# Projection matmuls accumulate all three split products in one 256-column PSUM tile, with simpler evacuation and padded SBUF layout

A Trainium2 kernel in Tile, reviewed for correctness before it was run.

## The reference

~~~python
import math
import jax, jax.numpy as jnp
from jax import lax
import numpy as np
D_MODEL = 2048
BATCH = 1
SEQ = 256
DEPTH = 2
N_MIXERS = 2
N_HEADS = 16
HEAD_DIM = D_MODEL // N_HEADS
DILATED_GROUPS = ((128, 1), (512, 4), (2048, 16))
N_GROUPS = len(DILATED_GROUPS)
D_FF = 5632
CONV_W = 3
NORM_EPS = 1e-5
ALIBI_MAX = 8.0
NEG_INF = -1e30
kernel_name = "hybrid_shortconv_dilated_alibi_encoder"
def alibi_slopes(n_heads):
    return jnp.asarray(2.0 ** (-ALIBI_MAX * np.arange(1, n_heads + 1) / n_heads), dtype=jnp.float32)
def rmsnorm(x, g):
    xf = x.astype(jnp.float32)
    y = xf * lax.rsqrt(jnp.mean(xf * xf, axis=-1, keepdims=True) + NORM_EPS)
    return (y * g.astype(jnp.float32)).astype(x.dtype)
def dwconv3(u, w, b):
    up = jnp.pad(u, ((0, 0), (1, 1), (0, 0)))
    return up[:, :-2] * w[0] + up[:, 1:-1] * w[1] + up[:, 2:] * w[2] + b
def short_conv_mixer(h, w_in, conv_w, conv_b, w_out):
    z = h @ w_in
    u, gate_b, gate_c = jnp.split(z, 3, axis=-1)
    y = gate_b * dwconv3(gate_c * u, conv_w, conv_b)
    return y @ w_out
def to_strided(x, d):
    B, S = x.shape[:2]
    rest = x.shape[2:]
    y = x.reshape((B, S // d, d) + rest)
    y = jnp.swapaxes(y, 1, 2)
    return y.reshape((B * d, S // d) + rest)
def from_strided(y, d, B):
    N, L = y.shape[:2]
    rest = y.shape[2:]
    z = y.reshape((B, d, L) + rest)
    z = jnp.swapaxes(z, 1, 2)
    return z.reshape((B, L * d) + rest)
def banded_attention(q, k, v, slopes, dil, half):
    N, L, H, Dh = q.shape
    blk = half
    nb = -(-L // blk)
    Lp = nb * blk
    qb = jnp.pad(q, ((0, 0), (0, Lp - L), (0, 0), (0, 0))).reshape(N, nb, blk, H, Dh)
    kp = jnp.pad(k, ((0, 0), (blk, Lp - L + blk), (0, 0), (0, 0))).reshape(N, nb + 2, blk, H, Dh)
    vp = jnp.pad(v, ((0, 0), (blk, Lp - L + blk), (0, 0), (0, 0))).reshape(N, nb + 2, blk, H, Dh)
    kw = jnp.concatenate([kp[:, :-2], kp[:, 1:-1], kp[:, 2:]], axis=2)
    vw = jnp.concatenate([vp[:, :-2], vp[:, 1:-1], vp[:, 2:]], axis=2)
    qi = jnp.arange(Lp).reshape(nb, blk)
    kj = jnp.arange(nb)[:, None] * blk + jnp.arange(3 * blk)[None, :] - blk
    delta = jnp.abs(kj[:, None, :] - qi[:, :, None])
    valid = (delta <= half) & ((kj >= 0) & (kj < L))[:, None, :]
    s = jnp.einsum('nbqhd,nbkhd->nbhqk', qb, kw).astype(jnp.float32) * (Dh ** -0.5)
    bias = -slopes[None, :, None, None] * (dil * delta).astype(jnp.float32)[:, None, :, :]
    s = jnp.where(valid[:, None, :, :][None], s + bias[None], NEG_INF)
    m = jnp.max(s, axis=-1, keepdims=True)
    p = jnp.exp(s - m)
    den = jnp.sum(p, axis=-1)
    o = jnp.einsum('nbhqk,nbkhd->nbqhd', p, vw.astype(jnp.float32))
    den_t = jnp.swapaxes(den, 2, 3)
    o = o / den_t[..., None]
    lse = jnp.swapaxes(m[..., 0], 2, 3) + jnp.log(den_t)
    return o.reshape(N, Lp, H, Dh)[:, :L], lse.reshape(N, Lp, H)[:, :L]
def dilated_attention_mixer(h, w_qkv, w_out):
    B, S, D = h.shape
    qkv = (h @ w_qkv).reshape(B, S, N_GROUPS, 3, N_HEADS, HEAD_DIM)
    slopes = alibi_slopes(N_HEADS)
    outs, lses = [], []
    for g, (window, dil) in enumerate(DILATED_GROUPS):
        half = (window // 2) // dil
        q = to_strided(qkv[:, :, g, 0], dil)
        k = to_strided(qkv[:, :, g, 1], dil)
        v = to_strided(qkv[:, :, g, 2], dil)
        o, lse = banded_attention(q, k, v, slopes, dil, half)
        outs.append(from_strided(o, dil, B))
        lses.append(from_strided(lse, dil, B))
    wts = jax.nn.softmax(jnp.stack(lses, axis=0), axis=0)
    o = jnp.sum(wts[..., None] * jnp.stack(outs, axis=0), axis=0)
    return o.reshape(B, S, D).astype(h.dtype) @ w_out
def conv_ffn(h, w_up, conv_w, conv_b, w_down):
    u = dwconv3(h @ w_up, conv_w, conv_b)
    a, b = jnp.split(u, 2, axis=-1)
    return (jax.nn.silu(a) * b) @ w_down
def setup_inputs(seed: int = 0) -> dict:
    key = jax.random.key(seed)
    ks = jax.random.split(key, 16)
    D, F = D_MODEL, D_FF
    n_a = (DEPTH + N_MIXERS - 1) // N_MIXERS
    n_b = DEPTH // N_MIXERS
    nrm = lambda k, shape, s: jax.random.normal(k, shape, jnp.float32) * s
    return {
        "x": nrm(ks[0], (BATCH, SEQ, D), 1.0),
        "mix_norm_g": 1.0 + nrm(ks[1], (DEPTH, D), 0.02),
        "ffn_norm_g": 1.0 + nrm(ks[2], (DEPTH, D), 0.02),
        "final_norm_g": 1.0 + nrm(ks[3], (D,), 0.02),
        "sc_w_in": nrm(ks[4], (n_a, D, 3 * D), D ** -0.5),
        "sc_conv_w": nrm(ks[5], (n_a, CONV_W, D), CONV_W ** -0.5),
        "sc_conv_b": nrm(ks[6], (n_a, D), 0.01),
        "sc_w_out": nrm(ks[7], (n_a, D, D), D ** -0.5),
        "attn_w_qkv": nrm(ks[8], (n_b, D, N_GROUPS * 3 * N_HEADS * HEAD_DIM), D ** -0.5),
        "attn_w_out": nrm(ks[9], (n_b, N_HEADS * HEAD_DIM, D), (N_HEADS * HEAD_DIM) ** -0.5),
        "ffn_w_up": nrm(ks[10], (DEPTH, D, 2 * F), D ** -0.5),
        "ffn_conv_w": nrm(ks[11], (DEPTH, CONV_W, 2 * F), CONV_W ** -0.5),
        "ffn_conv_b": nrm(ks[12], (DEPTH, 2 * F), 0.01),
        "ffn_w_down": nrm(ks[13], (DEPTH, F, D), F ** -0.5),
    }
def reference(x, mix_norm_g, ffn_norm_g, final_norm_g, sc_w_in, sc_conv_w, sc_conv_b, sc_w_out,
              attn_w_qkv, attn_w_out, ffn_w_up, ffn_conv_w, ffn_conv_b, ffn_w_down):
    for i in range(DEPTH):
        h = rmsnorm(x, mix_norm_g[i])
        j = i // N_MIXERS
        if i % N_MIXERS == 0:
            x = x + short_conv_mixer(h, sc_w_in[j], sc_conv_w[j], sc_conv_b[j], sc_w_out[j])
        else:
            x = x + dilated_attention_mixer(h, attn_w_qkv[j], attn_w_out[j])
        h = rmsnorm(x, ffn_norm_g[i])
        x = x + conv_ffn(h, ffn_w_up[i], ffn_conv_w[i], ffn_conv_b[i], ffn_w_down[i])
    return rmsnorm(x, final_norm_g)
_drawn_inputs = setup_inputs
def setup_inputs(seed=0):
    import zlib
    import numpy as np
    out = dict(_drawn_inputs(seed))
    spreads = {}
    factors = {'ffn_norm_g': 3.462, 'final_norm_g': 2.944, 'sc_conv_b': 6.7, 'ffn_conv_b': 7.172}
    for name, (base, spread) in spreads.items():
        noise = np.random.default_rng([zlib.crc32(name.encode()), seed]).standard_normal(out[name].shape)
        drawn = base * np.exp(spread * noise) if base else spread * noise
        out[name] = __import__('jax').numpy.asarray(drawn.astype(out[name].dtype))
    for name, factor in factors.items():
        out[name] = (out[name] * factor).astype(out[name].dtype)
    return out
~~~

## The kernel before

This version passed the check below.

~~~python
from collections import deque
from contextlib import ExitStack
import numpy as np
import concourse.bass as bass
import concourse.tile as tile
from concourse import mybir
from concourse._compat import with_exitstack
F32 = mybir.dt.float32
F32R = mybir.dt.float32r
AF = mybir.ActivationFunctionType
ALU = mybir.AluOpType
AX = mybir.AxisListType
P = 128
T = 256
D = 2048
KT = D // P
FF = 5632
NF = FF // P
CH = 11
NCH = NF // CH
H = 16
G = 3
EPS = 1e-5
ALIBI_MAX = 8.0
SLOPES = [float(v) for v in (2.0 ** (-ALIBI_MAX * np.arange(1, H + 1) / H)).astype(np.float32)]
RAW = 4
QSCALE = float(P) ** -0.5
@with_exitstack
def encoder_kernel(ctx: ExitStack, tc: tile.TileContext, xT, gs, scw, fcw, dist, w_first, w_in, w_so, w_v, w_qk, w_ao, w_up, w_dn, out):
    nc = tc.nc
    pe, dve, act = nc.tensor, nc.vector, nc.scalar
    cp = ctx.enter_context(tc.tile_pool(name="const", bufs=1))
    wp = ctx.enter_context(tc.tile_pool(name="weights", bufs=1))
    tp = ctx.enter_context(tc.tile_pool(name="temps", bufs=2))
    pp = ctx.enter_context(tc.tile_pool(name="psum", bufs=4, space=bass.MemoryType.PSUM))
    x = cp.tile([P, KT, T], F32, name="x")
    h = cp.tile([P, KT, 2 * T], F32R, name="h")
    g_sb = cp.tile([P, 5, KT], F32, name="g_sb")
    scw_sb = cp.tile([P, KT, 4], F32, name="scw_sb")
    fcw_sb = cp.tile([P, 2, 2 * NF, 4], F32, name="fcw_sb")
    ones = cp.tile([P, P], F32, name="ones")
    ident = cp.tile([P, P], F32, name="ident")
    acc = cp.tile([P, T], F32, name="acc")
    rr = cp.tile([P, T], F32, name="rr")
    eps = cp.tile([P, 2], F32, name="eps")
    rc = cp.tile([P, 2], F32, name="rc")
    dve.memset(ones, 1.0)
    dve.memset(eps, EPS)
    act.activation(rc, eps, AF.Sqrt)
    nc.sync.dma_start(g_sb, gs)
    nc.gpsimd.memset(ident, 0.0)
    nc.gpsimd.affine_select(
        out=ident, in_=ident, compare_op=ALU.not_equal, fill=1.0, base=0, pattern=[[-1, P]], channel_multiplier=1
    )
    def f32(ap):
        return ap.bitcast(F32)
    def split(hi, lo, src):
        ins = act.copy(hi, src)
        dve.tensor_sub(lo, src, f32(hi))
        return ins
    def load_w(src, n):
        raw = wp.tile([P, KT, P], F32, name="raw", tag="raw", bufs=RAW)
        nc.sync.dma_start(raw[:, :n, :], src)
        parts = []
        for k0 in range(0, n, 8):
            m = min(8, n - k0)
            w2 = wp.tile([P, 2, 8, P], F32R, name="w2", tag="w2", bufs=4)
            split(w2[:, 0, :m, :], w2[:, 1, :m, :], raw[:, k0 : k0 + m, :])
            parts += [(w2, k) for k in range(m)]
        return parts
    def mm1(ps, w, a, start, stop):
        pe.matmul(ps, w[:, 0, :], a, start=start, stop=False)
        return pe.matmul(ps[:, :T], w[:, 1, :], a[:, :T], start=False, stop=stop)
    def mm(ps, parts, a, ks):
        n = len(parts)
        ks = list(ks)
        while ks:
            w2 = parts[ks[0]][0]
            now = [k for k in ks if parts[k][0] is w2]
            ks = ks[len(now) :]
            for k in now:
                pe.matmul(ps, w2[:, 0, parts[k][1], :], a[:, k, :], start=k == 0, stop=False)
            for k in now:
                ins = pe.matmul(ps[:, :T], w2[:, 1, parts[k][1], :], a[:, k, :T], start=False, stop=k == n - 1)
        return ins
    def new_ps():
        return pp.tile([P, 2 * T], F32, name="ps", tag="ps", bufs=4)
    def gathered(ps, tag):
        tmp = tp.tile([P, T], F32, name="tmp", tag="tmp")
        act.copy(tmp, ps[:, T:])
        e = tp.tile([P, T], F32, name="e", tag=tag)
        dve.tensor_add(e, ps[:, :T], tmp)
        return e
    def scaled(ps, tag, r, e=None):
        g = gathered(ps, tag)
        if e is None:
            e = g
        dve.tensor_mul(e, g, r)
        return e
    def conv(c, e, w):
        act.activation(c, e, AF.Identity, bias=w[:, 3:4], scale=w[:, 1:2])
        dve.scalar_tensor_tensor(c[:, 1:], e[:, : T - 1], w[:, 0:1], c[:, 1:], op0=ALU.mult, op1=ALU.add)
        dve.scalar_tensor_tensor(c[:, : T - 1], e[:, 1:], w[:, 2:3], c[:, : T - 1], op0=ALU.mult, op1=ALU.add)
    def times_g(j, norm, halves):
        g = g_sb[:, norm, j : j + 1]
        hi, lo, s = h[:, j, :T], h[:, j, T:], x[:, j, :]
        if halves:
            hi, lo = (v.rearrange("p (i m) -> p i m", i=2) for v in (hi, lo))
            s = s.rearrange("p (m i) -> p i m", i=2)
        act.mul(hi, s, g)
        dve.scalar_tensor_tensor(lo, s, g, f32(hi), op0=ALU.mult, op1=ALU.subtract)
    def squares(j):
        if j == 0:
            act.square(acc, x[:, j, :])
        else:
            sq = tp.tile([P, T], F32, name="sq", tag="sq")
            act.square(sq, x[:, j, :])
            dve.tensor_add(acc, acc, sq)
    def ready(j, norm, halves):
        times_g(j, norm, halves)
        squares(j)
    def newton(r, v, t, whole=True):
        dve.tensor_mul(t, r, r)
        dve.tensor_mul(t, t, v)
        dve.tensor_scalar(t, t, -0.5, 1.5, op0=ALU.mult, op1=ALU.add)
        if whole:
            dve.tensor_mul(r, r, t)
    def rms():
        ps = pp.tile([P, 2 * T], F32, name="stat", tag="s", bufs=2)
        pe.matmul(ps[:, :T], ones, acc, start=True, stop=True)
        v = tp.tile([P, T], F32, name="v", tag="tmp")
        dve.tensor_scalar(v, ps[:, :T], 1.0 / D, EPS, op0=ALU.mult, op1=ALU.add)
        sd = tp.tile([P, T], F32, name="sd", tag="sq")
        act.activation(sd, v, AF.Sqrt)
        dve.reciprocal(rr, sd)
        newton(rr, v, tp.tile([P, T], F32, name="t", tag="sq"))
    def add_to_x(ps, j):
        e = gathered(ps, "e0")
        dve.tensor_add(x[:, j, :], x[:, j, :], e)
    def short_conv():
        with tc.tile_pool(name="sc", bufs=1) as sp:
            y = sp.tile([P, KT, 2 * T], F32R, name="y")
            def gate(j, es):
                u, c, b = es
                dve.tensor_mul(u, u, c)
                cv = sp.tile([P, T], F32, name="cv", tag="cv", bufs=2)
                conv(cv, u, scw_sb[:, j, :])
                dve.tensor_mul(b, b, cv)
                split(y[:, j, :T], y[:, j, T:], b)
            pss = [new_ps() for _ in range(3)]
            k0 = 0
            for n in (1, 1, 2, 2, 3, 3, 2, 1, 1):
                ks = slice(k0, k0 + n)
                nc.sync.dma_start(x[:, ks, :], xT[:, ks, :])
                raw = sp.tile([P, 3, 3 * P], F32, name="raw3", tag="raw3", bufs=3)
                nc.sync.dma_start(raw[:, :n, :], w_first[:, ks, :])
                for k in range(k0, k0 + n):
                    times_g(k, 0, False)
                w2 = sp.tile([P, 2, 3, 3 * P], F32R, name="w2s", tag="w2s", bufs=2)
                ins = split(w2[:, 0, :n, :], w2[:, 1, :n, :], raw[:, :n, :])
                for part in range(3):
                    for k in range(k0, k0 + n):
                        w = w2[:, :, k - k0, part * P : (part + 1) * P]
                        mm1(pss[part], w, h[:, k, :], k == 0, k == KT - 1)
                k0 += n
            nc.sync.dma_start(scw_sb, scw)
            for j in range(1, KT):
                es = []
                for part in range(3):
                    w = load_w(w_in[3 * j + part - 3], KT)
                    if j == 1 and part == 0:
                        first = [gathered(ps, f"e{part}") for part, ps in enumerate(pss)]
                        with tc.issue_after(ins.ins):
                            for k in range(KT):
                                squares(k)
                    ps = new_ps()
                    ins = mm(ps, w, h, range(KT))
                    if j == 1 and part == 1:
                        with tc.issue_after(ins.ins):
                            rms()
                        for e in first:
                            dve.tensor_mul(e, e, rr)
                        gate(0, first)
                        nc.sync.dma_start(fcw_sb, fcw)
                    if j == 1 and part == 0:
                        es.append(gathered(ps, "e0"))
                        continue
                    if j == 1 and part == 1:
                        dve.tensor_mul(es[0], es[0], rr)
                    es.append(scaled(ps, f"e{part}", rr))
                gate(j, es)
            for j in range(KT):
                w = load_w(w_so[j], KT)
                ps = new_ps()
                mm(ps, w, y, range(KT))
                add_to_x(ps, j)
                ready(j, 1, False)
    def last(ps, parts, a, j):
        xj = x[:, j, :]
        for k in range(CH):
            w2, i = parts[k]
            pe.matmul(ps[:, :T], w2[:, 0, i, :], a[:, k, T:], start=k == 0, stop=False)
            pe.matmul(ps[:, :T], w2[:, 1, i, :], a[:, k, :T], start=False, stop=False)
            pe.matmul(ps[:, :T], w2[:, 0, i, :], a[:, k, :T], start=False, stop=k == CH - 1)
        dve.tensor_add(xj, xj, ps[:, :T])
        if j < KT - 1:
            squares(j)
            act.mul(xj, xj, g_sb[:, 4, j : j + 1])
            return
        sq = tp.tile([P, T], F32, name="sq", tag="sq")
        act.square(sq, xj)
        st = pp.tile([P, 2 * T], F32, name="stat", tag="s", bufs=2)
        for n, src in enumerate((acc, sq)):
            for i in range(2):
                pe.matmul(
                    st[:, i : i + 1], src[:, i * P : (i + 1) * P], ones[:, 0:1], start=n == 0 and i == 0, stop=n == 1 and i == 1
                )
        dve.tensor_scalar_mul(xj, xj, g_sb[:, 4, j : j + 1])
        v = tp.tile([P, 2], F32, name="v", tag="m")
        dve.tensor_scalar(v, st[:, :2], 1.0 / D, EPS, op0=ALU.mult, op1=ALU.add)
        act.activation(rc, st[:, :2], AF.Sqrt, bias=eps[:, 0:1], scale=1.0 / D)
        dve.reciprocal(rc, rc)
        t = tp.tile([P, 2], F32, name="t", tag="den")
        newton(rc, v, t, False)
        dg = tp.tile([P, T], F32, name="dg", tag="e0")
        for i in range(2):
            dve.tensor_scalar(
                dg[:, i * P : (i + 1) * P], ident, rc[:, i : i + 1], t[:, i : i + 1], op0=ALU.mult, op1=ALU.mult
            )
        rb = pp.tile([P, 2 * T], F32, name="rb", tag="s", bufs=2)
        pe.matmul(rb[:, :T], ones, dg, start=True, stop=True)
        k0 = 0
        for n in (1, 2, 3, 4, 4, 2):
            ks = slice(k0, k0 + n)
            dve.tensor_mul(x[:, ks, :], x[:, ks, :], rb[:, :T].rearrange("p (a t) -> p a t", a=1).broadcast_to((P, n, T)))
            nc.sync.dma_start(out[:, ks, :], x[:, ks, :])
            k0 += n
    def ffn(l, nxt, halves):
        with tc.tile_pool(name=f"ff{l}", bufs=1) as sp:
            def up(c):
                a = sp.tile([P, CH, 2 * T], F32R, name="a", tag="a", bufs=2)
                for i in range(CH):
                    f = c * CH + i
                    cs = []
                    for part in range(2):
                        w = load_w(w_up[l, 2 * f + part], KT)
                        ps = new_ps()
                        mm(ps, w, h, range(KT))
                        if f == 0 and part == 0:
                            rms()
                        e = scaled(ps, f"e{part}", rr)
                        cv = sp.tile([P, T], F32, name="cv", tag=f"cv{part}", bufs=2)
                        conv(cv, e, fcw_sb[:, l, part * NF + f, :])
                        if part == 0:
                            act.activation(cv, cv, AF.Silu)
                        cs.append(cv)
                    dve.tensor_mul(cs[0], cs[0], cs[1])
                    split(a[:, i, :T], a[:, i, T:], cs[0])
                return a
            def down(c, a):
                for j in range(KT):
                    w = load_w(w_dn[l, c, j], CH)
                    ps = new_ps()
                    if c == NCH - 1 and nxt == 4:
                        last(ps, w, a, j)
                        continue
                    mm(ps, w, a, range(CH))
                    add_to_x(ps, j)
                    if c == NCH - 1:
                        ready(j, nxt, halves)
            a = up(0)
            for c in range(1, NCH):
                b = up(c)
                down(c - 1, a)
                a = b
            if nxt == 4:
                warm = tp.tile([P, 2], F32, name="warm", tag="den")
                act.activation(warm, f32(a[:, CH - 1, :2]), AF.Sqrt, bias=eps[:, 0:1], scale=0.0)
            down(NCH - 1, a)
    def attention():
        with tc.tile_pool(name="att", bufs=1) as sp:
            o = sp.tile([P, H, 2 * T], F32R, name="o")
            ds = sp.tile([P, 2, 2 * T], F32, name="ds")
            act.dma_start(ds, dist)
            rp = sp.tile([P, T], F32, name="rp")
            rq = sp.tile([P, T], F32, name="rq")
            vs = {}
            heads = {}
            tasks = deque()
            def norms():
                rms()
                dve.tensor_copy(rp.rearrange("p (i m) -> p i m", i=2), rr.rearrange("p (m i) -> p i m", i=2))
                dve.tensor_scalar_mul(rq, rp, QSCALE)
                for i in range(2):
                    ps = pp.tile([P, 2 * T], F32, name="stat", tag="s", bufs=2)
                    pe.transpose(ps[:, :P], rp[:, i * P : (i + 1) * P], ident)
                    dve.tensor_copy(rc[:, i : i + 1], ps[:, 0:1])
            def v_unit(hp, g):
                first = hp == 0 and g == 0
                if g == 0:
                    v = sp.tile([P, 2, 2, T], F32R, name="v", tag="v0", bufs=2)
                else:
                    v = sp.tile([P, 2, T], F32, name="v", tag=f"v{g}", bufs=2)
                ps = [new_ps(), new_ps()]
                for k0 in range(0, KT, 8):
                    raw = wp.tile([P, 8, T], F32, name="rawv", tag="raw", bufs=RAW)
                    nc.sync.dma_start(raw, w_v[3 * hp + g, :, k0 * T : (k0 + 8) * T])
                    for k1 in range(k0, k0 + 8, 4):
                        w2 = wp.tile([P, 4, 2, T], F32R, name="w2v", tag="w2", bufs=4)
                        split(w2[:, :, 0, :], w2[:, :, 1, :], raw[:, k1 - k0 : k1 - k0 + 4, :])
                        for k in range(k1, k1 + 4):
                            for i in range(2):
                                pe.matmul(ps[i], h[:, k, i * P : (i + 1) * P], w2[:, k - k1, :, :], start=k == 0, stop=False)
                        for k in range(k1, k1 + 4):
                            for i in range(2):
                                pe.matmul(
                                    ps[i][:, :T], h[:, k, T + i * P : T + (i + 1) * P], w2[:, k - k1, 0, :],
                                    start=False, stop=k == KT - 1,
                                )
                if first:
                    norms()
                for i in range(2):
                    tmp = tp.tile([P, T], F32, name="tmp", tag="tmp")
                    act.mul(tmp, ps[i][:, T:], rc[:, i : i + 1])
                    e = tp.tile([P, T], F32, name="e", tag="e0") if g == 0 else v[:, i, :]
                    dve.scalar_tensor_tensor(e, ps[i][:, :T], rc[:, i : i + 1], tmp, op0=ALU.mult, op1=ALU.add)
                    if g == 0:
                        split(v[:, i, 0, :], v[:, i, 1, :], e)
                vs[hp, g] = v
            def qk_unit(hd, g, part):
                w = load_w(w_qk[(hd * G + g) * 2 + part], KT)
                ps = new_ps()
                mm(ps, w, h, range(KT))
                r = rp if part else rq
                if g == 0:
                    e = scaled(ps, "e1", r)
                    t = sp.tile([P, 2 * T], F32R, name="qk", tag=f"qk{part}", bufs=2)
                    split(t[:, :T], t[:, T:], e)
                else:
                    t = sp.tile([P, T], F32, name="qkf", tag=f"qkf{part}", bufs=3)
                    scaled(ps, "e1", r, t)
                heads[hd, g, part] = t
            def mm3(out, l, lc, r, rc_, start, stop):
                lh, ll = l[:, lc], l[:, lc.start + T : lc.stop + T]
                rh, rl = r[:, rc_], r[:, rc_.start + T : rc_.stop + T]
                pe.matmul(out, lh, rh, start=start, stop=False)
                pe.matmul(out, lh, rl, start=False, stop=False)
                pe.matmul(out, ll, rh, start=False, stop=stop)
            def scores(hd, g):
                q, k = heads.pop((hd, g, 0)), heads.pop((hd, g, 1))
                if g == 0:
                    heads[hd] = [pp.tile([P, 2 * T], F32, name="s", tag="s", bufs=2) for _ in range(2)]
                for i in range(2):
                    s = heads[hd][i]
                    c = slice(i * P, (i + 1) * P)
                    if g == 0:
                        mm3(s[:, :T], q, c, k, slice(0, T), True, True)
                    else:
                        pe.matmul(s[:, T + (g - 1) * P : T + g * P], q[:, c], k[:, c], start=True, stop=True)
            def softmax(hd, i):
                s = heads[hd][i]
                b = sp.tile([P, 2 * T], F32, name="b", tag="b", bufs=2)
                dve.scalar_tensor_tensor(b, ds[:, i, :], -SLOPES[hd], s, op0=ALU.mult, op1=ALU.add)
                m = tp.tile([P, 1], F32, name="m", tag="m")
                dve.tensor_reduce(m, b, axis=AX.X, op=ALU.max, negate=True)
                den = tp.tile([P, 1], F32, name="den", tag="den")
                act.activation(b, b, AF.Exp, bias=m, accum_out=den)
                inv = tp.tile([P, 1], F32, name="inv", tag="inv")
                dve.reciprocal(inv, den)
                dve.tensor_scalar_mul(b, b, inv)
                heads[hd, "p", i] = b
            def transposes(hd, i):
                b = heads.pop((hd, "p", i))
                pt = pp.tile([P, 4, P], F32, name="pt", tag="pt", bufs=1)
                for n in range(4):
                    pe.transpose(pt[:, n, :], b[:, n * P : (n + 1) * P], ident)
                if i == 0:
                    heads[hd, "t"] = (
                        sp.tile([P, 2, 2, T], F32R, name="pT", tag="pT", bufs=1),
                        sp.tile([P, 2, T], F32, name="pF", tag="pF", bufs=1),
                    )
                t, tf = heads[hd, "t"]
                c = slice(i * P, (i + 1) * P)
                split(t[:, 0, :, c], t[:, 1, :, c], pt[:, 0:2, :])
                act.copy(tf[:, :, c], pt[:, 2:4, :])
            def pv(hd):
                t, tf = heads.pop((hd, "t"))
                c = slice((hd % 2) * P, (hd % 2 + 1) * P)
                ot = pp.tile([P, T], F32, name="ot", tag="ot", bufs=1)
                v = vs[hd // 2, 0]
                for j in range(2):
                    for vi, ti in ((0, 0), (0, 1), (1, 0)):
                        pe.matmul(ot, v[:, j, vi, c], t[:, ti, j, :], start=j == vi == ti == 0, stop=False)
                for g in (1, 2):
                    v = vs[hd // 2, g]
                    for i in range(2):
                        q = slice(i * P, (i + 1) * P)
                        pe.matmul(ot[:, q], v[:, i, c], tf[:, g - 1, q], start=False, stop=g == 2 and i == 1)
                hi, lo = (o[:, hd, z : z + T].rearrange("p (m i) -> p i m", i=2) for z in (0, T))
                src = ot.rearrange("p (i m) -> p i m", i=2)
                act.copy(hi, src)
                dve.tensor_sub(lo, src, f32(hi))
            def step(n=1):
                for _ in range(n):
                    if tasks:
                        tasks.popleft()()
            for hp in range(H // 2):
                for g in range(G):
                    v_unit(hp, g)
                    step()
                for hd in (2 * hp, 2 * hp + 1):
                    for g in range(G):
                        qk_unit(hd, g, 0)
                        step()
                        qk_unit(hd, g, 1)
                        step()
                        tasks.append(lambda hd=hd, g=g: scores(hd, g))
                    tasks.append(lambda hd=hd: (softmax(hd, 0), softmax(hd, 1)))
                    tasks.append(lambda hd=hd: transposes(hd, 0))
                    tasks.append(lambda hd=hd: transposes(hd, 1))
                    tasks.append(lambda hd=hd: pv(hd))
            first = []
            for j in range(2):
                w = load_w(w_ao[j], KT)
                ps = new_ps()
                mm(ps, w, o, range(KT - 1))
                step(3)
                first.append((ps, w))
            while tasks:
                step()
            for j in range(KT):
                if j < 2:
                    ps, w = first[j]
                    mm(ps, w, o, range(KT - 1, KT))
                else:
                    w = load_w(w_ao[j], KT)
                    ps = new_ps()
                    mm(ps, w, o, range(KT))
                add_to_x(ps, j)
                ready(j, 3, False)
    short_conv()
    ffn(0, 2, True)
    attention()
    ffn(1, 4, False)
def distances():
    big = np.float32(1e33)
    r = np.arange(P)
    out = np.full((P, 2, 2 * T), big, np.float32)
    for i in range(2):
        tq = (2 * r + i)[:, None]
        tk = np.concatenate([2 * r, 2 * r + 1])[None, :]
        d = np.abs(tq - tk)
        out[:, i, :T] = np.where(d <= 64, d, big)
        tk = (2 * r + i)[None, :]
        d = np.abs(tq - tk)
        for n, (dil, half) in enumerate(((4, 64), (16, 64))):
            out[:, i, T + n * P : T + (n + 1) * P] = np.where((d % dil == 0) & (d // dil <= half), d, big)
    return out
def kernel(x, mix_norm_g, ffn_norm_g, final_norm_g, sc_w_in, sc_conv_w, sc_conv_b, sc_w_out,
           attn_w_qkv, attn_w_out, ffn_w_up, ffn_conv_w, ffn_conv_b, ffn_w_down):
    import concourse.bacc as bacc
    from concourse.bass_utils import run_bass_kernel_spmd
    def arr(a):
        return np.asarray(a)
    def con(a):
        return np.ascontiguousarray(a)
    def tiles(w):
        w = arr(w)
        *b, k, n = w.shape
        w = w.reshape(*b, k // P, P, n // P, P)
        nb = len(b)
        w = w.transpose(*range(nb), nb + 2, nb + 1, nb, nb + 3)
        return w.reshape(*b, n // P, P, k // P * P)
    def vec(v):
        v = arr(v)
        v = v.reshape(*v.shape[:-1], v.shape[-1] // P, P)
        return np.moveaxis(v, -1, 0)
    xT = con(arr(x)[0].T.reshape(KT, P, T).transpose(1, 0, 2))
    gs = con(np.stack(
        [vec(arr(mix_norm_g)[0]), vec(arr(ffn_norm_g)[0]), vec(arr(mix_norm_g)[1]), vec(arr(ffn_norm_g)[1]), vec(final_norm_g)],
        axis=1))
    scw = con(np.concatenate([vec(arr(sc_conv_w)[0]), vec(sc_conv_b)], axis=1).transpose(0, 2, 1))
    fcw = con(np.concatenate([vec(ffn_conv_w), vec(ffn_conv_b)[:, :, None, :]], axis=2).transpose(0, 1, 3, 2))
    w_in = tiles(arr(sc_w_in)[0]).reshape(3, KT, P, KT * P)
    w_in = con(w_in[[0, 2, 1]].transpose(1, 0, 2, 3)).reshape(3 * KT, P, KT * P)
    w_first = con(w_in[:3].reshape(3, P, KT, P).transpose(1, 2, 0, 3)).reshape(P, KT, 3 * P)
    w_so = con(tiles(arr(sc_w_out)[0]))
    qkv = arr(attn_w_qkv)[0].reshape(KT, P, G, 3, H, P)
    w_qk = con(qkv[:, :, :, :2].transpose(4, 2, 3, 1, 0, 5)).reshape(H * G * 2, P, KT * P)
    w_v = con(qkv[:, :, :, 2].reshape(KT, P, G, H // 2, 2 * P).transpose(3, 2, 1, 0, 4)).reshape(H // 2 * G, P, KT * 2 * P)
    w_ao = con(tiles(arr(attn_w_out)[0]))
    w_up = tiles(ffn_w_up).reshape(2, 2, NF, P, KT * P)
    w_up = con(w_up.transpose(0, 2, 1, 3, 4)).reshape(2, 2 * NF, P, KT * P)
    w_dn = arr(ffn_w_down).reshape(2, NCH, CH, P, KT, P)
    w_dn = con(w_dn.transpose(0, 1, 4, 3, 2, 5)).reshape(2, NCH, KT, P, CH * P)
    named = dict(xT=xT, gs=gs, scw=scw, fcw=fcw, dist=distances(), w_first=w_first, w_in=w_in[3:], w_so=w_so, w_v=w_v, w_qk=w_qk,
                 w_ao=w_ao, w_up=w_up, w_dn=w_dn)
    nc = bacc.Bacc("TRN2", target_bir_lowering=False, num_devices=1)
    arrays, args = {}, {}
    for name, a in named.items():
        arrays[f"in_{name}"] = a
        args[name] = nc.dram_tensor(f"in_{name}", a.shape, mybir.dt.from_np(a.dtype), kind="ExternalInput").ap()
    args["out"] = nc.dram_tensor("out_y", (P, KT, T), F32, kind="ExternalOutput").ap()
    with tile.TileContext(nc) as tc:
        encoder_kernel(tc, **args)
    r = run_bass_kernel_spmd(nc, [arrays], core_ids=[0])
    y = np.asarray(r.results[0]["out_y"])
    return con(y.transpose(1, 0, 2).reshape(D, T).T)[None]
~~~

## The change

The change sends every hi/lo product of a split-float32 matmul into one `[P, T]` PSUM tile. The products hi·hi, hi·lo and lo·hi now add up in the accumulator, where before two halves of a `[P, 2 * T]` tile were summed afterwards. The `gathered` step and its extra ScalarE copy and VectorE add disappear, so `scaled`, `add_to_x` and the value projection read PSUM directly. Small constants move ahead of `x` and a few padding tiles shift the SBUF layout.

~~~diff
--- before.py
+++ after.py
@@ -23,8 +23,9 @@
 EPS = 1e-5
 ALIBI_MAX = 8.0
 SLOPES = [float(v) for v in (2.0 ** (-ALIBI_MAX * np.arange(1, H + 1) / H)).astype(np.float32)]
 RAW = 4
+TPAD = 16
 QSCALE = float(P) ** -0.5
 @with_exitstack
 def encoder_kernel(ctx: ExitStack, tc: tile.TileContext, xT, gs, scw, fcw, dist, w_first, w_in, w_so, w_v, w_qk, w_ao, w_up, w_dn, out):
     nc = tc.nc
@@ -32,19 +33,21 @@
     cp = ctx.enter_context(tc.tile_pool(name="const", bufs=1))
     wp = ctx.enter_context(tc.tile_pool(name="weights", bufs=1))
     tp = ctx.enter_context(tc.tile_pool(name="temps", bufs=2))
     pp = ctx.enter_context(tc.tile_pool(name="psum", bufs=4, space=bass.MemoryType.PSUM))
+    g_sb = cp.tile([P, 5, KT], F32, name="g_sb")
+    eps = cp.tile([P, 2], F32, name="eps")
+    rc = cp.tile([P, 2], F32, name="rc")
+    cp.tile([P, 16], F32, name="pad0")
     x = cp.tile([P, KT, T], F32, name="x")
     h = cp.tile([P, KT, 2 * T], F32R, name="h")
-    g_sb = cp.tile([P, 5, KT], F32, name="g_sb")
     scw_sb = cp.tile([P, KT, 4], F32, name="scw_sb")
     fcw_sb = cp.tile([P, 2, 2 * NF, 4], F32, name="fcw_sb")
     ones = cp.tile([P, P], F32, name="ones")
     ident = cp.tile([P, P], F32, name="ident")
     acc = cp.tile([P, T], F32, name="acc")
     rr = cp.tile([P, T], F32, name="rr")
-    eps = cp.tile([P, 2], F32, name="eps")
-    rc = cp.tile([P, 2], F32, name="rc")
+    cp.tile([P, 48], F32, name="pad1")
     dve.memset(ones, 1.0)
     dve.memset(eps, EPS)
     act.activation(rc, eps, AF.Sqrt)
     nc.sync.dma_start(g_sb, gs)
@@ -68,35 +71,32 @@
             split(w2[:, 0, :m, :], w2[:, 1, :m, :], raw[:, k0 : k0 + m, :])
             parts += [(w2, k) for k in range(m)]
         return parts
     def mm1(ps, w, a, start, stop):
-        pe.matmul(ps, w[:, 0, :], a, start=start, stop=False)
-        return pe.matmul(ps[:, :T], w[:, 1, :], a[:, :T], start=False, stop=stop)
+        pe.matmul(ps, w[:, 0, :], a[:, :T], start=start, stop=False)
+        pe.matmul(ps, w[:, 0, :], a[:, T:], start=False, stop=False)
+        return pe.matmul(ps, w[:, 1, :], a[:, :T], start=False, stop=stop)
     def mm(ps, parts, a, ks):
         n = len(parts)
         ks = list(ks)
         while ks:
             w2 = parts[ks[0]][0]
             now = [k for k in ks if parts[k][0] is w2]
             ks = ks[len(now) :]
             for k in now:
-                pe.matmul(ps, w2[:, 0, parts[k][1], :], a[:, k, :], start=k == 0, stop=False)
+                pe.matmul(ps, w2[:, 0, parts[k][1], :], a[:, k, :T], start=k == 0, stop=False)
             for k in now:
-                ins = pe.matmul(ps[:, :T], w2[:, 1, parts[k][1], :], a[:, k, :T], start=False, stop=k == n - 1)
+                pe.matmul(ps, w2[:, 0, parts[k][1], :], a[:, k, T:], start=False, stop=False)
+            for k in now:
+                ins = pe.matmul(ps, w2[:, 1, parts[k][1], :], a[:, k, :T], start=False, stop=k == n - 1)
         return ins
+    tp.tile([P, TPAD], F32, name="padt", tag="padt", bufs=1)
     def new_ps():
-        return pp.tile([P, 2 * T], F32, name="ps", tag="ps", bufs=4)
-    def gathered(ps, tag):
-        tmp = tp.tile([P, T], F32, name="tmp", tag="tmp")
-        act.copy(tmp, ps[:, T:])
-        e = tp.tile([P, T], F32, name="e", tag=tag)
-        dve.tensor_add(e, ps[:, :T], tmp)
-        return e
+        return pp.tile([P, T], F32, name="ps", tag="ps", bufs=4)
     def scaled(ps, tag, r, e=None):
-        g = gathered(ps, tag)
         if e is None:
-            e = g
-        dve.tensor_mul(e, g, r)
+            e = tp.tile([P, T], F32, name="e", tag=tag)
+        dve.tensor_mul(e, ps, r)
         return e
     def conv(c, e, w):
         act.activation(c, e, AF.Identity, bias=w[:, 3:4], scale=w[:, 1:2])
         dve.scalar_tensor_tensor(c[:, 1:], e[:, : T - 1], w[:, 0:1], c[:, 1:], op0=ALU.mult, op1=ALU.add)
@@ -134,10 +134,9 @@
         act.activation(sd, v, AF.Sqrt)
         dve.reciprocal(rr, sd)
         newton(rr, v, tp.tile([P, T], F32, name="t", tag="sq"))
     def add_to_x(ps, j):
-        e = gathered(ps, "e0")
-        dve.tensor_add(x[:, j, :], x[:, j, :], e)
+        dve.tensor_add(x[:, j, :], x[:, j, :], ps)
     def short_conv():
         with tc.tile_pool(name="sc", bufs=1) as sp:
             y = sp.tile([P, KT, 2 * T], F32R, name="y")
             def gate(j, es):
@@ -168,9 +167,13 @@
                 es = []
                 for part in range(3):
                     w = load_w(w_in[3 * j + part - 3], KT)
                     if j == 1 and part == 0:
-                        first = [gathered(ps, f"e{part}") for part, ps in enumerate(pss)]
+                        first = []
+                        for part, ps in enumerate(pss):
+                            e = tp.tile([P, T], F32, name="e", tag=f"e{part}")
+                            act.copy(e, ps)
+                            first.append(e)
                         with tc.issue_after(ins.ins):
                             for k in range(KT):
                                 squares(k)
                     ps = new_ps()
@@ -182,9 +185,11 @@
                             dve.tensor_mul(e, e, rr)
                         gate(0, first)
                         nc.sync.dma_start(fcw_sb, fcw)
                     if j == 1 and part == 0:
-                        es.append(gathered(ps, "e0"))
+                        e = tp.tile([P, T], F32, name="e", tag="e0")
+                        act.copy(e, ps)
+                        es.append(e)
                         continue
                     if j == 1 and part == 1:
                         dve.tensor_mul(es[0], es[0], rr)
                     es.append(scaled(ps, f"e{part}", rr))
@@ -196,14 +201,10 @@
                 add_to_x(ps, j)
                 ready(j, 1, False)
     def last(ps, parts, a, j):
         xj = x[:, j, :]
-        for k in range(CH):
-            w2, i = parts[k]
-            pe.matmul(ps[:, :T], w2[:, 0, i, :], a[:, k, T:], start=k == 0, stop=False)
-            pe.matmul(ps[:, :T], w2[:, 1, i, :], a[:, k, :T], start=False, stop=False)
-            pe.matmul(ps[:, :T], w2[:, 0, i, :], a[:, k, :T], start=False, stop=k == CH - 1)
-        dve.tensor_add(xj, xj, ps[:, :T])
+        mm(ps, parts, a, range(CH))
+        dve.tensor_add(xj, xj, ps)
         if j < KT - 1:
             squares(j)
             act.mul(xj, xj, g_sb[:, 4, j : j + 1])
             return
@@ -307,24 +308,25 @@
                     nc.sync.dma_start(raw, w_v[3 * hp + g, :, k0 * T : (k0 + 8) * T])
                     for k1 in range(k0, k0 + 8, 4):
                         w2 = wp.tile([P, 4, 2, T], F32R, name="w2v", tag="w2", bufs=4)
                         split(w2[:, :, 0, :], w2[:, :, 1, :], raw[:, k1 - k0 : k1 - k0 + 4, :])
-                        for k in range(k1, k1 + 4):
-                            for i in range(2):
-                                pe.matmul(ps[i], h[:, k, i * P : (i + 1) * P], w2[:, k - k1, :, :], start=k == 0, stop=False)
+                        for z in range(2):
+                            for k in range(k1, k1 + 4):
+                                for i in range(2):
+                                    pe.matmul(
+                                        ps[i], h[:, k, i * P : (i + 1) * P], w2[:, k - k1, z, :], start=k == z == 0, stop=False
+                                    )
                         for k in range(k1, k1 + 4):
                             for i in range(2):
                                 pe.matmul(
-                                    ps[i][:, :T], h[:, k, T + i * P : T + (i + 1) * P], w2[:, k - k1, 0, :],
+                                    ps[i], h[:, k, T + i * P : T + (i + 1) * P], w2[:, k - k1, 0, :],
                                     start=False, stop=k == KT - 1,
                                 )
                 if first:
                     norms()
                 for i in range(2):
-                    tmp = tp.tile([P, T], F32, name="tmp", tag="tmp")
-                    act.mul(tmp, ps[i][:, T:], rc[:, i : i + 1])
                     e = tp.tile([P, T], F32, name="e", tag="e0") if g == 0 else v[:, i, :]
-                    dve.scalar_tensor_tensor(e, ps[i][:, :T], rc[:, i : i + 1], tmp, op0=ALU.mult, op1=ALU.add)
+                    act.mul(e, ps[i], rc[:, i : i + 1])
                     if g == 0:
                         split(v[:, i, 0, :], v[:, i, 1, :], e)
                 vs[hp, g] = v
             def qk_unit(hd, g, part):
~~~

## The check

The check is the build for the chip, then a run in the instruction-level simulator with its race detector on. The run must end, and the outputs must be finite and agree with the reference within bounds. The ways it can end:

A. it passes
B. a data race: two accesses to the same memory (SBUF, PSUM or DRAM) that nothing orders, a PSUM bank conflict among them
C. a semaphore race: a wait that different increments can meet, or an increment or clear that is not ordered with a wait and can change what the wait sees
D. deadlock or hang: instructions wait on each other for ever, whether the build finds the cycle, the simulator stops, or the run times out
E. NaN or inf turns up in an output or on the way
F. wrong values: finite, but they differ from the reference by more than the check allows
G. a read of memory that was never written or still holds another tile's data, or an access out of bounds
H. the build refuses the kernel: no space, an operand or instruction that the hardware rules do not allow, or a check of the builder such as low-precision accumulation
I. the chip stops the program with an error

## The review, before the run

**Least trusted place: the first trips of `short_conv` at j = 1.** The old code saved the first three projections with a list comprehension, `[gathered(ps, f"e{part}") for part, ps in enumerate(pss)]`. Its `part` and `ps` were local to the comprehension. The new code is a plain statement, `for part, ps in enumerate(pss):`, inside `for part in range(3):`. It rebinds the outer `part`.

Trace j = 1, first trip:
- `load_w` runs with part = 0, so the weights are right.
- The inner loop ends and leaves part = 2.
- `ps = new_ps()` repairs `ps`, but nothing repairs `part`.
- After `mm`, `if j == 1 and part == 1` is false.
- `if j == 1 and part == 0` is also false, so the branch that saves the raw result and does `continue` never runs.
- Control reaches `es.append(scaled(ps, f"e{part}", rr))`, which issues `dve.tensor_mul(e, ps, rr)` with tag `e2`.

At that point `rr` has no writer. Its only writers are in `rms()`: `dve.reciprocal(rr, sd)` and then the Newton step. The first call to `rms()` comes on the next trip, where the range iterator sets part = 1. Program order is read first, write later, so dependency tracking only makes the later write wait for the read. `rr` is in the `bufs=1` const pool, with no earlier occupant, so the bytes were never written.

If the read were let through, `es[0]` would be NaN. The later `dve.tensor_mul(es[0], es[0], rr)` keeps it NaN, and `gate(1, es)` would put it in `y[:, 1, :]`, then in every row of `x`. If the read were let through, the same fault could therefore be reported as NaN. The root event is the read of unwritten `rr`.

The rest of that trip would survive. `es` still gets three entries. Tag `e2` serves `first[2]`, `es[0]` and `es[2]` from two slots, and `first[2]` is released after `gate(0, first)`, before `es[2]` is needed. No slot deadlock follows.

**PSUM.** Tags `ps` 4, `s` 2, `pt` 1 and `ot` 1 make 8 banks with each tile padded to a bank. Smaller `ps` tiles do not share banks, so one group's start cannot clear another's bits.

**Accumulation flags.** `mm` starts only on k = 0 of the hi·hi pass and stops on the last lo·hi matmul. Chunks of 8+8 and 8+3 are handled by `now`. The attention output split into `range(KT - 1)` and `range(KT - 1, KT)` has one start. In `v_unit`, `start=k == z == 0` is true only for k = z = 0. `mm1` is consistent.

**Shapes.** `a[:, k, :T]`, `a[:, k, T:]` and `w2[:, k - k1, z, :]` are all 256 columns into `[P, T]`. Safe.

**VectorE PSUM operands.** `dve.tensor_add(x[:, j, :], x[:, j, :], ps)` and `dve.tensor_mul(e, ps, r)` each take one PSUM input. Safe under the Trainium skill's "PSUM — Partial Sum Buffer", which allows at most one tensor input from PSUM.

**SBUF space.** With 32-byte rounding, const is about 55.9 KB, weights 65.5 KB, temps 10.5 KB and attention 79.9 KB. That is 211,840 bytes per partition against about 212,992. The pads add 320 bytes and still fit. `pad0`, `pad1` and `padt` are never accessed.

**Numerics.** The same three products are summed in fp32, and only the order changes. Safe.

**Ordering.** Every new evacuation goes through tracked tiles. `issue_after(ins.ins)` still receives an instruction from `split` or `mm`.

A 2%, B 1%, C 1%, D 4%, E 22%, F 2%, G 61%, H 6%, I 1%.

Forecast: G

## The result

The version read memory that it had not written, or went out of bounds.

~~~text
RuntimeError: Attempt to read data for sbuf tensor rr_78 (id: 16) accessed memory that's uninitialized
~~~

## The repair

A later version passed the same check. Against the failing version:

~~~diff
--- before.py
+++ after.py
@@ -36,8 +36,7 @@
     pp = ctx.enter_context(tc.tile_pool(name="psum", bufs=4, space=bass.MemoryType.PSUM))
     g_sb = cp.tile([P, 5, KT], F32, name="g_sb")
     eps = cp.tile([P, 2], F32, name="eps")
-    rc = cp.tile([P, 2], F32, name="rc")
-    cp.tile([P, 16], F32, name="pad0")
+    rc = cp.tile([P, 24], F32, name="rc")
     x = cp.tile([P, KT, T], F32, name="x")
     h = cp.tile([P, KT, 2 * T], F32R, name="h")
     scw_sb = cp.tile([P, KT, 4], F32, name="scw_sb")
@@ -45,11 +44,10 @@
     ones = cp.tile([P, P], F32, name="ones")
     ident = cp.tile([P, P], F32, name="ident")
     acc = cp.tile([P, T], F32, name="acc")
-    rr = cp.tile([P, T], F32, name="rr")
-    cp.tile([P, 48], F32, name="pad1")
+    rr = cp.tile([P, T + 48], F32, name="rr")[:, :T]
     dve.memset(ones, 1.0)
     dve.memset(eps, EPS)
-    act.activation(rc, eps, AF.Sqrt)
+    act.activation(rc[:, :2], eps, AF.Sqrt)
     nc.sync.dma_start(g_sb, gs)
     nc.gpsimd.memset(ident, 0.0)
     nc.gpsimd.affine_select(
@@ -91,7 +89,7 @@
         return ins
     tp.tile([P, TPAD], F32, name="padt", tag="padt", bufs=1)
     def new_ps():
-        return pp.tile([P, T], F32, name="ps", tag="ps", bufs=4)
+        return pp.tile([P, 2 * T], F32, name="ps", tag="ps", bufs=4)[:, :T]
     def scaled(ps, tag, r, e=None):
         if e is None:
             e = tp.tile([P, T], F32, name="e", tag=tag)
@@ -169,9 +167,9 @@
                     w = load_w(w_in[3 * j + part - 3], KT)
                     if j == 1 and part == 0:
                         first = []
-                        for part, ps in enumerate(pss):
-                            e = tp.tile([P, T], F32, name="e", tag=f"e{part}")
-                            act.copy(e, ps)
+                        for i in range(3):
+                            e = tp.tile([P, T], F32, name="e", tag=f"e{i}")
+                            act.copy(e, pss[i])
                             first.append(e)
                         with tc.issue_after(ins.ins):
                             for k in range(KT):
@@ -219,10 +217,10 @@
         dve.tensor_scalar_mul(xj, xj, g_sb[:, 4, j : j + 1])
         v = tp.tile([P, 2], F32, name="v", tag="m")
         dve.tensor_scalar(v, st[:, :2], 1.0 / D, EPS, op0=ALU.mult, op1=ALU.add)
-        act.activation(rc, st[:, :2], AF.Sqrt, bias=eps[:, 0:1], scale=1.0 / D)
-        dve.reciprocal(rc, rc)
+        act.activation(rc[:, :2], st[:, :2], AF.Sqrt, bias=eps[:, 0:1], scale=1.0 / D)
+        dve.reciprocal(rc[:, :2], rc[:, :2])
         t = tp.tile([P, 2], F32, name="t", tag="den")
-        newton(rc, v, t, False)
+        newton(rc[:, :2], v, t, False)
         dg = tp.tile([P, T], F32, name="dg", tag="e0")
         for i in range(2):
             dve.tensor_scalar(
~~~

## Which parts matter

Each of these was run through the same check:

- only the part of the repair at lines 39 to 40 (from `rc = cp.tile([P, 2], F32, name="rc")`) of the failing version: was refused by the build ("AssertionError: activation free size mismatch: AP[0] has 24 elements per partition, AP[1] has 2 elements per partition /   line 506, in kernel: encoder_kernel(tc, **args) /   line 51, in encoder_kernel: act.activation(rc, eps, AF.Sqrt)")
- only the part of the repair at lines 48 to 52 (from `rr = cp.tile([P, T], F32, name="rr")`) of the failing version: read memory that it had not written, or went out of bounds, as before
- only the part of the repair at lines 94 to 94 (from `return pp.tile([P, T], F32, name="ps", tag="ps", bufs=4)`) of the failing version: read memory that it had not written, or went out of bounds, as before
- only the part of the repair at lines 172 to 174 (from `for part, ps in enumerate(pss):`) of the failing version: passed the check
- only the part of the repair at lines 222 to 225 (from `act.activation(rc, st[:, :2], AF.Sqrt, bias=eps[:, 0:1], scale=1.0 / D`) of the failing version: read memory that it had not written, or went out of bounds, as before

## Why

The fault is a loop variable that overwrites another of the same name. In the failing version, inside `for part in range(3):`, the block for `j == 1 and part == 0` runs `for part, ps in enumerate(pss):`. `pss` has three entries, so this loop leaves `part` at 2. The version before used a list comprehension there, whose `part` and `ps` stayed local to it.

The order of events at j = 1, on the first trip of the `part` loop, is as follows.

- `load_w(w_in[3 * j + part - 3], KT)` runs while `part` is still 0, so the weights are the right ones.
- The inner loop copies the three PSUM results to `first` and leaves `part` at 2.
- `ps = new_ps()` gives `ps` a new value, so the overwriting of `ps` does no harm. `mm` then fills it.
- `if j == 1 and part == 1` is false, so `rms()` is not called on this trip. That call also belongs to the next trip in the intended order.
- The second `if j == 1 and part == 0` is now false as well. The branch with `act.copy(e, ps)` and `continue` is skipped.
- Control falls through to `es.append(scaled(ps, f"e{part}", rr))`, which issues `dve.tensor_mul(e, ps, r)` with `r` bound to `rr`.

The only writers of `rr` are inside `rms()`, first `dve.reciprocal(rr, sd)` and then `newton`. The first `rms()` call comes on the next trip, when the `range(3)` iterator sets `part` to 1. Code order is therefore read first, write later. Dependency tracking makes that later write wait for the read; it cannot supply a value to a read that precedes every write. The simulator reports this as a read of `rr_78` that is "uninitialized". The message does not name the instruction, but this multiply is the only reader of `rr` ahead of its first writer in the code.

The lines of the repair that remove the fault replace the inner loop with `for i in range(3):`, tag `f"e{i}"` and `act.copy(e, pss[i])`. `part` stays 0, so the raw product is saved, `continue` is taken, and `dve.tensor_mul(es[0], es[0], rr)` scales it on the next trip after `rms()`. This is a cure, because the intended order returns and nothing is filled in merely to satisfy the checker. The run with only these lines passed the check.

The other lines have nothing to do with the fault. These are the widened `rc` with its `rc[:, :2]` uses, the widened `rr` in place of `pad1`, and `new_ps` returning a slice of a `[P, 2 * T]` tile. The `rr` part, the `new_ps` part and the `rc[:, :2]` uses in `last` each left the failure as it was when run alone. The widened `rc` alone was refused by the build, because `act.activation(rc, eps, AF.Sqrt)` then pairs 24 elements with 2. It needs its companion lines. Since the version with the loop repaired passes without any of them, the unaccessed pad tiles and the narrower PSUM tile are not faults under this check.

The evidence does not settle what the output would have been had the read been allowed. It also does not show what the layout lines of the repair were for.

## On a chip

The fault would do harm on a chip, since the code multiplies `es[0]` by whatever bytes lie in `rr` and the next trip multiplies it by the true `rr` as well, so, unless those bytes happen to be 1.0, `y[:, 1, :]` and then all of `x` come out wrong. This rests on the code alone; no chip run is shown, and nothing shown says what those bytes would hold.

## The review in hindsight

The review found the fault and chose the right letter. The deciding step was to follow `part` through the statement that replaced the comprehension: "The inner loop ends and leaves part = 2." It then tested each later condition against that value and looked for the writers of `rr`, finding the first one a trip too late. It also checked that `ps` was rebound harmlessly and that the weights were loaded before the overwrite, so it isolated the one damaged name.

It left one consequence unsaid. Even with a valid `rr`, the skipped `continue` would have scaled `es[0]` twice, so the branch was wrong quite apart from the uninitialised read.

Its findings that the pads, the narrower PSUM tile and the summing order were harmless are supported by the run that repaired only the loop and passed.

## What to carry to other kernels

When a comprehension is unrolled into a plain loop, compare its loop variables with every enclosing one and with the names tested further down in the same body. A builder script can lose a branch this way without any Python error. Then check that each persistent tile has a writer ahead of its first reader in code order, because tracked dependencies order accesses but do not create a missing earlier write.
